# A change to a kernel

A Trainium2 kernel in raw Bass. Each change is traced through the code before it is run; then its result is given, and at the end why.

## The inputs

From the reference program:

~~~python
D_MODEL = 1024
BATCH = 1
SEQ = 256
DEPTH = 2
EPS = 1e-6
D_FF = -(-8 * D_MODEL // (3 * 256)) * 256
POOL_WINDOWS = (2, 4, 8, 16)
POOL_WIDTH = D_MODEL // 2
POOL_GROUP = POOL_WIDTH // len(POOL_WINDOWS)
HGRN_HEADS = 4
HGRN_DK = 128
HGRN_DV = (D_MODEL // 2) // HGRN_HEADS
HGRN_CHUNK = 64
HGRN_KW = HGRN_HEADS * HGRN_DK
HGRN_VW = HGRN_HEADS * HGRN_DV
HYB_IN = POOL_WIDTH + 2 * HGRN_KW + 2 * HGRN_VW
HYB_OUT = POOL_WIDTH + HGRN_VW
DIL_GROUPS = ((128, 1), (512, 4), (2048, 16))
ATT_HEADS_PER_GROUP = 8
ATT_HEAD_DIM = 64
ATT_GROUP_WIDTH = ATT_HEADS_PER_GROUP * ATT_HEAD_DIM
N_ATT_HEADS = len(DIL_GROUPS) * ATT_HEADS_PER_GROUP
ATT_QKV = 3 * len(DIL_GROUPS) * ATT_GROUP_WIDTH
ATT_OUT = ATT_GROUP_WIDTH
REL_BUCKETS = 32
REL_MAX_DIST = 2048
N_HYB = (DEPTH + 1) // 2
N_ATT = DEPTH // 2
HEAD_DIM = 128
BLOCK = 128
GRID_W = 64
NEG_INF = -1e30
RET_HEADS = D_MODEL // 256
RET_DK = 128
RET_DV = 256
RET_CHUNK = 128
RET_THETA = 10000.0
SWA_KV_HEADS = 2
def setup_inputs(seed=0):
    out = dict(first_inputs(seed))
    for name, value in second_inputs(seed + 1).items():
        if name != "x":
            out[name + "_2"] = value
    return out
def setup_inputs(seed=0):
    import zlib
    import numpy as np
    out = dict(_drawn_inputs(seed))
    spreads = {}
    factors = {'ret_norm_2': 4.264,
     'swa_q_norm_2': 8.0,
     'swa_k_norm_2': 8.0,
     'swa_sink_2': 8.0,
     'ax_q_norm_2': 8.0,
     'ax_k_norm_2': 8.0}
    for name, (base, spread) in spreads.items():
        noise = np.random.default_rng([zlib.crc32(name.encode()), seed]).standard_normal(out[name].shape)
        drawn = base * np.exp(spread * noise) if base else spread * noise
        out[name] = __import__('jax').numpy.asarray(drawn.astype(out[name].dtype))
    for name, factor in factors.items():
        out[name] = (out[name] * factor).astype(out[name].dtype)
    return out
~~~

## The kernel

This version passes the check below. Parts that the changes do not touch are left out, as marked.

~~~python
from contextlib import ExitStack
import concourse.bass as bass
from concourse import mybir
F32 = mybir.dt.float32
F32R = mybir.dt.float32r
ALU = mybir.AluOpType
ACT = mybir.ActivationFunctionType
AX = mybir.AxisListType.X
P = 128
S = 256
D = 1024
KD = D // P
# ... lines 13 to 21 left out
HL = 4
NM = 8
DG, DH, DE = 3, 8, 64
DIL_SCALE = DE ** -0.5
HEAD_SCALE = P ** -0.5
VLEN_DIL, VLEN_SWA = 384, 512
PHASES = [("hyb_in", 10), ("hyb_out", 4), ("ffn0", 3 * NG1), ("qkv", 18), ("att_out", 2), ("ffn1", 3 * NG1),
          ("even_in", 18), ("even_out", 8), ("mlp0", 2 * NG2), ("odd_in", 6), ("odd_out", 4), ("mlp1", 2 * NG2)]
FIRST, _n = {}, 0
# ... lines 31 to 37 stand in the diff
    FIRST[_name] = _n
    _n += _k
LOADS = _n
HALVES = 2 * LOADS
BLOCK0 = {"hyb_in": 0, "qkv": 5, "even_in": 14, "odd_in": 23}
# ... lines 43 to 50 left out
lb_done att_zero gg_zero cols_in const_in wrow_in0 wrow_in1 grow_in sil_c ada_in0 ada_in1 ada_in2 ada_in3 ada_step ada_used gates_sum gates_ready x_in
raw_in0 raw_in1 raw_in2 raw_in3 raw_in4 raw_in5 hi_ready lo_ready pe_used y_bank
ssq_y mean_y root_y y_gated x_ready x_half ssq_x mean_x root_x xn_ready diag_ready mod_ready turned h32_ready hhi_ready hlo_ready
proj_free
gate_sum val_sum gate_ready hid_ready hhid_hi hhid_lo
msum mrelu mhid mhid_hi mhid_lo
band_in lb_step lb_act pool_d pool_dc pool_y pool_yc
# ... lines 58 to 66 left out
def program(nc, t):
    with ExitStack() as ctx:
# ... lines 69 to 72 left out
        def sb(stack, name, shape, dt=F32):
            return stack.enter_context(nc.sbuf_tensor(name, shape, dt))
        ps = ctx.enter_context(nc.psum_tensor("ps", [P, 8, 512], F32))
# ... lines 76 to 79 left out
        x = sb(ctx, "x", [P, 2, D])
        hboth = sb(ctx, "hboth", [P, 2, KD, S], F32R)
# ... lines 82 to 84 left out
        ident = sb(ctx, "ident", [P, P])
        ones = sb(ctx, "ones", [P, P])
        scol = sb(ctx, "scol", [P, 8, KD])
        shcol = sb(ctx, "shcol", [P, 8, KD])
        sc = sb(ctx, "sc", [P, KD])
        stat = sb(ctx, "stat", [P, 16])
        small = sb(ctx, "small", [P, 6, 16])
        diag = sb(ctx, "diag", [P, P])
        with ExitStack() as first:
            ada_ring = sb(first, "ada_ring", [P, 4, D])
            acc_a = sb(first, "acc_a", [P, D])
            scrow = sb(first, "scrow", [P, D])
            gg = sb(first, "gg", [P, 2, D])
            grow = sb(first, "grow", [P, D])
# ... lines 99 to 104 stand in the diff
            with ExitStack() as r:
                sb(r, "skew1", [P, 8])
                tmp1 = sb(r, "tmp1", [P, 2, 512])
                hid1 = sb(r, "hid1", [P, 2, 512])
                acc_b = sb(r, "acc_b", [P, 2 * 512])
                hidhi1 = sb(r, "hidhi1", [P, 2, 512], F32R)
                hidlo1 = sb(r, "hidlo1", [P, 2, 512], F32R)
            with ExitStack() as r:
                f1 = sb(r, "f1", [P, 12, S])
# ... lines 114 to 125 stand in the diff
                tok2 = sb(r, "tok2", [P, 2, 1536])
                dbias = sb(r, "dbias", [P, 2, DG, S])
                prob2 = sb(r, "prob2", [P, 2, 2, 9 * P])
        with ExitStack() as r:
            xn2 = sb(r, "xn2", [P, 2, D])
# ... lines 131 to 160 left out
        def flat(bank, n=2):
            return ps[:, bank:bank + n, :].rearrange("p a b -> p (a b)")
# ... lines 163 to 170 left out
        def bcast(ap, n):
            return ap.unsqueeze(1).to_broadcast([ap.shape[0], n, ap.shape[1]])
# ... lines 173 to 203 left out
        def splits_after(j, k):
            if j == 0:
                return [(k + 1) // 2] if k in (1, 3, 5) else []
            at = (3, 7) if j % 2 == 0 else (7, 7)
# ... lines 208 to 260 left out
        HYB = [("A", 0, 0), ("B", 1024, 4), ("B", 512, 0), ("A", 1536, 512), ("B", 2048, 8)]
# ... lines 262 to 269 left out
        def _(sp):
            def ring_free(at):
                if at - RAW in ADA_AT:
                    sp.wait_ge(s["ada_used"], ADA_AT.index(at - RAW) + 1)
                elif at >= RAW:
                    sp.wait_ge(s["lo_ready"], 2 * HYB_AT.index(at - RAW) + 2)
# ... lines 276 to 287 left out
            def load(n, it, src):
                ap, k = src
                if isinstance(it, int) and max(EARLY, len(HYB_AT)) <= n < FIRST["ffn0"]:
                    sp.wait_ge(s["lo_ready"], 2 * (n - EARLY) + 2)
                if isinstance(it, int) and n < RAW + len(HYB_AT):
                    ring_free(ring(n))
                else:
                    sp.wait_ge(s["lo_ready"], 2 * (n - RAW) + 2 + 12 * it)
                dst = raw[:, slot(n), :].rearrange("p (k n) -> p k n", k=k)
                sp.dma_start(dst, ap).then_inc(raw_in[slot(n)], 16)
            def proj(n, w, blocks, it=0, step=0):
                for b, (_, col0, _) in enumerate(blocks):
                    for kh in range(2):
                        load(n + 2 * b + kh, it, src_cols(w, col0 + step * it, kh))
            def swiglu(n, layer):
# ... lines 303 to 305 left out
                with sp.Fori(0, (NG1 - 1) // 2) as i:
# ... lines 307 to 311 left out
            def mlp(n, layer, iters):
                wi, wo = up2[layer], down2[layer]
                load(n, 0, src_up(wi, 0))
                with sp.Fori(0, iters) as i:
                    for j in range(3):
                        load(n + 1 + 2 * j, i, src_up(wi, (3 * i + j + 1) * GW))
                        load(n + 2 + 2 * j, i, src_down(wo, (3 * i + j) * GW))
                for g in range(3 * iters, NG2):
# ... lines 320 to 332 stand in the diff
            sp.wait_ge(ada_in[3], 16 * 5)
            swiglu(FIRST["ffn0"], 0)
            with sp.Fori(0, 2) as i:
                proj(FIRST["qkv"], t["att_w_qkv"][0], QKV_B, i, 1536)
            proj(FIRST["qkv"] + 12, t["att_w_qkv"][0], QKV_A)
# ... lines 338 to 340 left out
            proj(FIRST["even_in"], t["w_in_even_2"][0], EVEN)
# ... lines 342 to 345 left out
            proj(FIRST["odd_in"] + 1, t["w_in_odd_2"][0], ODD_Q)
# ... lines 347 to 350 left out
            for i, (tt, c) in enumerate(((0, slice(0, 512)), (0, slice(512, D)), (1, slice(0, 512)),
                                         (1, slice(512, 768)), (1, slice(768, D)))):
                sp.wait_ge(s["x_ready"], 4 * 7 + i + 1)
                sp.dma_start(t["out"][0, tt * P:(tt + 1) * P, c], x[:, tt, c]).then_inc(s["out_done"], 16)
            sp.wait_ge(s["out_done"], 16 * 5)
        @block.gpsimd
        def _(pool):
# ... lines 358 to 361 left out
            def gate_rows(j, ks):
                for k in ks:
                    ada_load(GATE_ITEMS[j] + k, t["ada_w"][j // 2, j % 2][k * P:(k + 1) * P, 2 * D:])
# ... lines 365 to 367 left out
            def bias_row(j):
                if j < 2:
                    pool.wait_ge(s["gg_zero"], 1)
                    pool.dma_start(gg[0:1, j, :], row_of(t["ada_b"][j // 2, j % 2, 2 * D:], D)[0:1, :]) \
                        .then_inc(s[f"wrow_in{j}"], 16)
                    return
                pool.dma_start(gg[:, j % 2, :], row_of(t["ada_b"][j // 2, j % 2, 2 * D:], D)) \
                    .then_inc(s[f"wrow_in{j % 2}"], 16)
            def gain_row(j):
                if j:
                    pool.wait_ge(s["gates_ready"], j)
                pool.dma_start(grow[:, :], row_of(t["norm_post"][j // 2, j % 2], D)).then_inc(s["grow_in"], 16)
            pool.memset(att1[:, :, :], 0.0).then_inc(s["att_zero"], 1)
# ... lines 381 to 387 stand in the diff
            gate_rows(1, range(4))
            gain_row(1)
            gate_rows(1, range(4, 8))
            mod_rows(2, range(16))
# ... lines 392 to 402 left out
            pool.wait_ge(s["vec_out"], 32)
# ... lines 404 to 406 left out
                src = bass.AP(t["vec_dil"].tensor, t["vec_dil"].offset + h * VLEN_DIL,
                              [[1, P], [DH * VLEN_DIL, DG], [1, S]])
# ... lines 409 to 417 left out
                src = bass.AP(t["vec_swa"].tensor, t["vec_swa"].offset + h * VLEN_SWA, [[1, P], [1, 3 * P]])
# ... lines 419 to 423 left out
        def _(act):
            A = nc.scalar
            def split(H, it=0):
                if isinstance(it, int) and H >= HALVES:
                    return
                n, h = H // 2, H % 2
                if h == 0:
                    act.wait_ge(raw_in[slot(n)], in_count(n) + 16 * it)
                if H >= 4:
                    act.wait_ge(s["pe_used"], H - 3 + 12 * it)
                A.copy(whi[:, H % 4, :], raw[:, slot(n), h * HALF:(h + 1) * HALF]).then_inc(s["hi_ready"], 1)
            def evac(b, done, kind, dst, f, tok, it=0, per=0):
                act.wait_ge(s["pe_used"], done + 12 * it)
                pair = pair_of(b)
                if kind == "B":
                    out = f[:, bass.ds(dst + per * it, 4), :].rearrange("p a (i t) -> p a i t", i=2)
                    A.copy(out, unpaired(flat(pair), 4)).then_inc(s["proj_free"], 1)
                elif kind == "A":
                    A.copy(tok[:, :, dst:dst + 512].rearrange("p a (i t) -> p a i t", i=2),
                           unpaired(flat(pair), 2)).then_inc(s["proj_free"], 1)
                else:
                    A.copy(f[:, dst[0]:dst[0] + 2, :].rearrange("p a (i t) -> p a i t", i=2),
                           unpaired(ps[:, pair, :], 2))
                    A.copy(tok[:, :, dst[1]:dst[1] + 256].rearrange("p a (i t) -> p a i t", i=2),
                           unpaired(ps[:, pair + 1, :], 2)) \
                        .then_inc(s["proj_free"], 1)
            def proj(name, blocks, f, tok, at=0, it=0, per=0, last=None):
                for b, (kind, _, dst) in enumerate(blocks):
                    for q in range(4):
                        if b == last and q == 3:
                            evac(BLOCK0[name] + at + b, 2 * FIRST[name] + 4 * (at + b + 1), kind, dst, f, tok, it, per)
                        split(2 * (FIRST[name] + 2 * (at + b)) + 4 + q, it)
                    if b != last:
                        evac(BLOCK0[name] + at + b, 2 * FIRST[name] + 4 * (at + b + 1), kind, dst, f, tok, it, per)
# ... lines 458 to 460 left out
            def rsqrt(dst, src, scale, sem_ln, n_ln, sem_r):
                A.activation(dst, src, ACT.Ln, bias=eps[:, 0:1], scale=scale).then_inc(sem_ln, 1)
                act.wait_ge(sem_ln, n_ln)
                A.activation(dst, dst, ACT.Exp, scale=-0.5).then_inc(sem_r, 1)
            def tables(name):
                A.preload_act_table_set(name)
            LN_EXP, SILU = "natural_log_exp_and_others", "silu_and_others"
            eps = small[:, 5, 0:1]
            small_n = [0]
            def square_y(p, i):
                c = slice((i % 2) * 512, (i % 2 + 1) * 512)
                y_ready(act, p, i)
                A.activation(xn_of(p)[0][:, i // 2, c], ps[:, 4 + i, :], ACT.Square,
                             accum_out=stat[:, i:i + 1]).then_inc(s["ssq_y"], 1)
            def square_x(j, i):
# ... lines 476 to 479 left out
                else:
                    act.wait_ge(s["x_ready"], 4 * (j - 1) + i + 1) if j else act.wait_ge(s["x_in"], 16)
                A.activation(xn_of(j)[0][:, i // 2, c], x[:, i // 2, c], ACT.Square,
                             accum_out=stat[:, 4 + i:5 + i]).then_inc(s["ssq_x"], 1)
            def root(dst, half, total, sem_mean, n, sem_root):
                act.wait_ge(s[sem_mean], n)
                small_n[0] += 1
                A.activation(dst, half, ACT.Ln, bias=total, scale=1.0 / D).then_inc(s["act_step"], 1)
                act.wait_ge(s["act_step"], small_n[0])
                A.activation(dst, dst, ACT.Exp, scale=-0.5).then_inc(s[sem_root], 1)
            def root_y(p, tt):
                act.wait_ge(s["ssq_y"], 4 * p + 2 * tt + 2)
                root(small[:, 5, 1 + tt:2 + tt], stat[:, 2 * tt + 1:2 * tt + 2], small[:, 5, 5 + tt:6 + tt],
                     "mean_y", 2 * p + tt + 1, "root_y")
# ... lines 494 to 500 stand in the diff
                    square_y(j - 1, 1)
                    root_y(j - 1, 0)
                    square_y(j - 1, 2)
                    if j != 3:
                        square_x(j, 0)
                    square_y(j - 1, 3)
                    root_y(j - 1, 1)
                    if j == 3:
                        square_x(j, 0)
                else:
                    square_x(j, 0)
                square_x(j, 1)
                root_x(j, 0)
                square_x(j, 2)
                square_x(j, 3)
                root_x(j, 1)
            def pre(j):
                if j < 4:
                    act.wait_ge(s["mod_ready"], KD + j)
                for k in range(KD):
                    if j < 4 and k % 2:
                        act.wait_ge(s["h32_ready"], 4 * (j - 1) + k // 2 + 1)
                        A.copy(hhi[:, k, :], h32_slot(j, k)).then_inc(s["hhi_ready"], 1)
                    elif j < 4:
# ... lines 525 to 527 left out
                        A.activation(h32_slot(j, k), turned_ps(j, k), ACT.Identity, bias=shcol[:, j, k:k + 1],
                                     scale=scol[:, j, k:k + 1])
                        A.activation(hhi[:, k, :], turned_ps(j, k), ACT.Identity, bias=shcol[:, j, k:k + 1],
                                     scale=scol[:, j, k:k + 1]).then_inc(s["hhi_ready"], 1)
                    else:
                        act.wait_ge(s["turned"], 8 * j + bank_last(j, k) + 1)
                        A.activation(hhi[:, k, :], turned_ps(j, k), ACT.Copy,
                                     scale=scol[:, j, k:k + 1]).then_inc(s["hhi_ready"], 1)
                    for H in splits_after(j, k):
                        split(H)
            def swiglu(n, call):
                H0, G = 2 * n, NG1 * call
                def body(g, it=0, before=range(2), after=range(2, 6)):
# ... lines 541 to 550 left out
                    A.copy(hidhi1[:, g % 2, :], hid1[:, g % 2, :]).then_inc(s["hhid_hi"], 1)
# ... lines 552 to 564 left out
            def swiglu_summed(n):
# ... lines 566 to 569 left out
                def high(g, it=0):
# ... lines 571 to 573 left out
                    A.copy(hidhi1[:, g % 2, :], hid1[:, g % 2, :]).then_inc(s["hhid_hi"], 1)
# ... lines 575 to 602 left out
            def mlp(n, call, iters):
                H0, G = 2 * n, NG2 * call
                def body(g, it=0, splits=range(4)):
# ... lines 606 to 611 left out
                    A.activation(hid2[:, g % 3, :], tmp2[:, g % 3, :], ACT.Square).then_inc(s["mhid"], 1)
                    A.activation(hidhi2[:, g % 3, :], tmp2[:, g % 3, :], ACT.Square).then_inc(s["mhid_hi"], 1)
# ... lines 614 to 618 left out
                    body(g)
                with act.Fori(1, iters) as i:
                    for g in range(3):
                        body(g, i)
# ... lines 623 to 649 stand in the diff
                if k >= 4:
                    act.wait_ge(s["hlo_ready"], k - 3)
                A.activation(h32_slot(0, k), turned_ps(0, k), ACT.Identity, bias=shcol[:, 0, k:k + 1],
# ... lines 653 to 692 stand in the diff
                             scale=col("pool_scale", g)).then_inc(s["pool_yc"], 1)
            def level_copies(lv):
                (q4, k4), (qn, kn), _ = hgrn_level(lv)
                act.wait_ge(s["hg_prep"], 2)
# ... lines 697 to 700 left out
                A.copy(qn[:, :, 0, :], q4[:, :, 0, :])
                A.copy(kn[:, :, 1, :], k4[:, :, 1, :]).then_inc(s["hg_copied"], 1)
            def merge_blocks(lv):
# ... lines 704 to 706 left out
                scores = flat(hgrn_bank(lv)).rearrange("p (a b) -> p a b", a=8)
                for i in range(P // (2 * m)):
                    r, c = slice(2 * m * i, 2 * m * i + m), slice(2 * m * i + m, 2 * m * (i + 1))
                    ins = A.copy(att1[r, :, c], scores[r, :, c])
                ins.then_inc(s["hg_merged"], 1)
# ... lines 712 to 725 left out
            act.wait_ge(s["hg_scores"], NM + 1)
            A.copy(att1o[:, :, :].rearrange("p a b -> p (a b)"), ps[:, 2, :]).then_inc(s["hg_merged"], 1)
            act.wait_ge(s["proj_free"], 5)
            A.activation(fl[:, 2048:3072], fl[:, 2048:3072], ACT.Silu).then_inc(s["sig_ready"], 1)
# ... lines 730 to 755 left out
            def dl_exp(p, hd, tt):
                a, n, k = (0, 768, 4 * p + 2 * hd) if tt else (768, 384, 4 * p + 2 * hd + 1)
                act.wait_ge(s["dl_z"], k + 1)
                A.activation(prob2[:, p % 2, hd, a:a + n], prob2[:, p % 2, hd, a:a + n], ACT.Exp, scale=-1.0,
                             bias=small[:, 0, k:k + 1], accum_out=small[:, 1, k:k + 1]).then_inc(s["dl_e"], 1)
            def dl_copy(p, i):
                j0, j1 = dl_unit(i)
                act.wait_ge(s["dl_t"], 5 * p + i + 1)
                A.copy(pt2[:, j0 * P:j1 * P], dl_turned(p, i)).then_inc(s["dl_tc"], 1)
            def dl_hi(p):
                act.wait_ge(s["dl_y"], p + 1)
                A.copy(hhi[:, p, :], yd).then_inc(s["dl_yhi"], 1)
# ... lines 768 to 803 left out
            def sw_square(i):
                act.wait_ge(s["proj_free"], 15 + (i + 1) // 2)
# ... lines 806 to 814 left out
            def sw_khi(i):
                act.wait_ge(s["nr_done"], i + 1)
                A.copy(qkhi[:, i, :], f3l[:, SWA_CHUNKS[i]:SWA_CHUNKS[i] + 512]).then_inc(s["qkv_hi"], 1)
            def sw_exp(h):
                act.wait_ge(s["sw_z"], 2 * h + 2)
                for u in range(2):
                    p = prob3[:, h % 3, u * S:(u + 1) * S]
                    A.activation(p, p, ACT.Exp, scale=-1.0, bias=small[:, 0, 2 * h + u:2 * h + u + 1],
                                 accum_out=small[:, 1, 2 * h + u:2 * h + u + 1]).then_inc(s["sw_e"], 1)
                A.activation(small[:, 3, 2 * h:2 * h + 2], small[:, 0, 2 * h:2 * h + 2], ACT.Exp,
                             bias=sinkt[:, h:h + 1]).then_inc(s["sw_sink"], 1)
            def sw_copy(h):
# ... lines 827 to 829 left out
                A.copy(pt3[:, h % 2, :], ps[:, 2, :]).then_inc(s["sw_tc"], 1)
            def sw_yhi(i):
                act.wait_ge(s["sw_o"], 2 * i + 2)
                A.copy(yhi3[:, 2 * i:2 * i + 2, :].rearrange("p a b -> p (a b)"), ps[:, 3, :]).then_inc(s["sw_hi"], 1)
# ... lines 834 to 836 left out
            def ret_square(h):
# ... lines 838 to 840 left out
                A.activation(sq3[:, h % 2, :], ps[:, 2, :], ACT.Square).then_inc(s["rt_sq"], 1)
# ... lines 842 to 859 left out
            A.activation(lgam[:, 2, :], lgam[:, 1, :], ACT.Exp).then_inc(s["act_step"], 1)
            small_n[0] += 1
            act.wait_ge(s["act_step"], small_n[0])
            A.activation(lgam[:, 3, :], lgam[:, 2, :], ACT.Ln, bias=1.0).then_inc(s["dec_ready"], 1)
# ... lines 864 to 987 left out
            def ax_exp(h):
# ... lines 989 to 991 left out
                for u in range(2):
                    A.activation(prob3[:, h % 3, u * S:(u + 1) * S], ps[:, h % 2, u * S:(u + 1) * S], ACT.Exp,
                                 bias=small[:, 0, 2 * h + u:2 * h + u + 1],
                                 accum_out=small[:, 1, 2 * h + u:2 * h + u + 1]).then_inc(s["ax_e"], 1)
# ... lines 996 to 1073 left out
        def _(dve):
            V = nc.vector
            steps = [0]
            def link(ins):
                steps[0] += 1
                ins.then_inc(s["dve_step"], 1)
                dve.wait_ge(s["dve_step"], steps[0])
            def split(H, it=0):
                if isinstance(it, int) and H >= HALVES:
                    return
                n, h = H // 2, H % 2
                dve.wait_ge(s["hi_ready"], H + 1 + 12 * it)
                V.tensor_tensor(wlo[:, H % 4, :], raw[:, slot(n), h * HALF:(h + 1) * HALF],
                                whi[:, H % 4, :].bitcast(F32), ALU.subtract).then_inc(s["lo_ready"], 1)
# ... lines 1088 to 1090 left out
            def gate_items(j, acc, ks):
                for k in ks:
                    l = GATE_ITEMS[j] + k
                    row = ada_landed(l)
                    if k == 0 and j < 2:
                        dve.wait_ge(s[f"wrow_in{j}"], 16)
                        ins = V.scalar_tensor_tensor(out=acc[:, :], in0=row, scalar=sc[:, k:k + 1], in1=gg[:, j, :],
                                                     op0=ALU.mult, op1=ALU.add)
                    elif k == 0:
                        ins = V.tensor_scalar(acc[:, :], row, sc[:, k:k + 1], None, ALU.mult)
                    else:
                        dve.wait_ge(s["ada_step"], l)
                        ins = V.scalar_tensor_tensor(out=acc[:, :], in0=row, scalar=sc[:, k:k + 1], in1=acc[:, :],
                                                     op0=ALU.mult, op1=ALU.add)
                    ins.then_inc(s["ada_step"], 1)
# ... lines 1106 to 1109 left out
            def col_items(j, cs):
                for c in cs:
                    l = COL_ITEMS[j] + c
                    weighted_row(ada_landed(l), j, c).then_inc(s["ada_step"], 1)
                    if c == 15:
                        dve.wait_ge(s["ada_step"], l + 1)
                        V.tensor_tensor(scol[:, j, :], scol[:, j, :], col("g_pre", 8 * j, 8), ALU.mult) \
                            .then_inc(s["mod_ready"], 1)
            def first_chunk(k):
                at = ADA_AT[k]
# ... lines 1120 to 1151 left out
            def mean_x(j, tt):
                dve.wait_ge(s["ssq_x"], 4 * j + 2 * tt + 1)
                V.tensor_scalar(small[:, 5, 7 + tt:8 + tt], stat[:, 4 + 2 * tt:5 + 2 * tt], 1.0 / D, EPS, ALU.mult,
                                ALU.add).then_inc(s["mean_x"], 1)
# ... lines 1156 to 1179 left out
            def total_x(j):
# ... lines 1181 to 1183 left out
                V.tensor_tensor_reduce(out=xn_of(j)[0][:, 1, 768:D], in0=x[:, 1, 768:D], in1=x[:, 1, 768:D],
                                       scale=1.0 / D, scalar=stat[:, 8:9], op0=ALU.mult, op1=ALU.add,
                                       accum_out=small[:, 5, 8:9]).then_inc(s["mean_x"], 1)
# ... lines 1187 to 1196 left out
            def scaled_x(j):
                dve.wait_ge(s["root_x"], 2 * j + 1)
                V.tensor_scalar(xn_of(j)[0][:, 0, :], x[:, 0, :], r_x[:, 0:1], None, ALU.mult) \
                    .then_inc(s["xn_ready"], 1)
            def scaled_diag(j, tt):
                dve.wait_ge(s["root_x"], 2 * j + tt + 1)
                V.tensor_scalar(diag[:, :], ident[:, :], r_x[:, tt:tt + 1], None, ALU.mult) \
                    .then_inc(s["diag_ready"], 1)
            def scaled_x1(j):
                dve.wait_ge(s["root_x"], 2 * j + 2)
# ... lines 1207 to 1241 left out
            def pre(j):
# ... lines 1243 to 1248 left out
                if j < 4:
                    dve.wait_ge(s["mod_ready"], KD + j)
# ... lines 1251 to 1265 left out
            def proj(name, blocks, at=0, it=0):
                for b in range(len(blocks)):
                    for q in range(4):
                        split(2 * (FIRST[name] + 2 * (at + b)) + 4 + q, it)
# ... lines 1270 to 1381 left out
                    for g in range(3):
                        body(g, i)
                for g in range(3 * iters, NG2):
                    body(g, 0, SPLITS.get(g, range(4)))
# ... lines 1386 to 1414 stand in the diff
                first_low(k)
            lbt = small[:, 4, :]
            dve.wait_ge(s["lb_act"], 1)
            link(V.reciprocal(lbt[:, 0:4], stat[:, 12:16]))
            link(V.tensor_tensor(lbt[:, 4:8], stat[:, 12:16], lbt[:, 0:4], ALU.mult))
            link(V.tensor_tensor(lbt[:, 0:4], lbt[:, 4:8], lbt[:, 4:8], ALU.subtract))
            link(V.tensor_scalar(lbt[:, 0:4], lbt[:, 0:4], 0.0, None, ALU.max))
            V.tensor_scalar(lbt[:, 4:8], lbt[:, 0:4], -1.0, 1.0, ALU.mult, ALU.add).then_inc(s["lb_done"], 1)
            QG = bandqk[:, 0:1024]
# ... lines 1424 to 1437 stand in the diff
            tot = [fl[:, 1024:2048], tot2[:, :]]
            def merge(lv):
                dve.wait_ge(s["hg_scores"], lv + 1)
                if lv:
# ... lines 1442 to 1447 stand in the diff
            def level(lv):
                (q4, k4), (qn, kn), nb = hgrn_level(lv)
                m = 2 ** lv // 2
                if lv == 1:
                    dve.wait_ge(s["hg_prep"], 2)
# ... lines 1453 to 1458 left out
                V.tensor_tensor(qn[:, :, 1, :], q4[:, :, 1, :], t3[:, :, 0:1].to_broadcast([P, nb, m]), ALU.mult)
                V.tensor_tensor(kn[:, :, 0, :], k4[:, :, 0, :], t3[:, :, 1:2].to_broadcast([P, nb, m]), ALU.mult)
# ... lines 1461 to 1480 left out
            dve.wait_ge(s["sig_ready"], 4)
            for c in range(2):
# ... lines 1483 to 1487 left out
                V.tensor_tensor(yv, yv, fl[:, 2048 + 512 * c:2560 + 512 * c], ALU.mult).then_inc(s["hg_fin"], 1)
# ... lines 1489 to 1512 left out
            def dl_scores(p, hd):
# ... lines 1514 to 1518 left out
                for tt, a, n in ((1, 0, 768), (0, 768, 384)):
# ... lines 1520 to 1524 left out
                    V.tensor_tensor_reduce(out=out.rearrange("p (g s) -> p g s", g=DG), in0=src, in1=win,
                                           scale=-DIL_SCALE, scalar=3.0e38, op0=ALU.add, op1=ALU.min,
                                           accum_out=small[:, 0, k:k + 1]).then_inc(s["dl_z"], 1)
# ... lines 1528 to 1531 left out
            def dl_rcp(p):
                dve.wait_ge(s["dl_e"], 4 * p + 4)
                V.reciprocal(small[:, 2, 4 * p:4 * p + 4], small[:, 1, 4 * p:4 * p + 4]).then_inc(s["dl_r"], 1)
# ... lines 1535 to 1586 left out
            def sw_scores(h):
# ... lines 1588 to 1592 left out
                for u in range(2):
                    win = bass.AP(full.tensor, full.offset + 3 * P - 1 - u * P, [list(full.ap[0]), [-1, S]])
                    V.tensor_tensor_reduce(out=prob3[:, h % 3, u * S:(u + 1) * S], in0=ps[:, h % 2, u * S:(u + 1) * S],
                                           in1=win, scale=-1.0, scalar=nsink[:, h:h + 1], op0=ALU.add, op1=ALU.min,
                                           accum_out=small[:, 0, 2 * h + u:2 * h + u + 1]).then_inc(s["sw_z"], 1)
            def sw_divide(h):
# ... lines 1599 to 1603 left out
                for u in range(2):
                    p = prob3[:, h % 3, u * S:(u + 1) * S]
                    ins = V.tensor_scalar(p, p, small[:, 4, 2 * h + u:2 * h + u + 1], None, ALU.mult)
                ins.then_inc(s["sw_pn"], 1)
# ... lines 1608 to 1620 left out
            def ret_rope(u):
                f = f3l[:, S * u:S * (u + 1)]
                c, r = rs3[:, 0, 0:S], rs3[:, 1, 0:S]
                dve.wait_ge(s["proj_free"], 18 + u // 4)
# ... lines 1625 to 1797 left out
            def ax_divide(h):
                dve.wait_ge(s["ax_e"], 2 * h + 2)
                link(V.reciprocal(small[:, 4, 2 * h:2 * h + 2], small[:, 1, 2 * h:2 * h + 2]))
                for u in range(2):
                    p = prob3[:, h % 3, u * S:(u + 1) * S]
                    ins = V.tensor_scalar(p, p, small[:, 4, 2 * h + u:2 * h + u + 1], None, ALU.mult)
# ... lines 1804 to 1872 left out
        def _(pe):
            def mm(out, lhsT, rhs, first=True, last=True):
                return pe.matmul(out, lhsT, rhs, start=first, stop=last, skip_group_check=True)
# ... lines 1876 to 1889 left out
            def proj(name, blocks, at=0, it=0, j=None):
                for i, (kind, _, _) in enumerate(blocks):
                    b = BLOCK0[name] + at + i
                    pair = pair_of(b)
                    H0 = 2 * (FIRST[name] + 2 * (at + i))
                    if b >= 3:
                        pe.wait_ge(s["proj_free"], free_for(b) + 3 * it)
                    for h in range(4):
                        proj_half(kind, pair, H0 + h, h, it, j if i == 0 else None)
# ... lines 1899 to 1997 left out
            def turn(j, warm=0):
# ... lines 1999 to 2009 left out
                if j < 4:
                    pe.wait_ge(s["diag_ready"], j + 1)
                    for k in range(KD):
                        mm(turned_ps(j, k)[:, P:S], x[:, 1, k * P:(k + 1) * P], diag[:, :]).then_inc(s["turned"], 1)
# ... lines 2014 to 2066 left out
            def mlp(n, call, j, iters):
# ... lines 2068 to 2083 left out
                with pe.Fori(1, iters) as i:
                    for g in range(3):
                        body(g, i)
                for g in range(3 * iters, NG2):
# ... lines 2088 to 2094 stand in the diff
                for tt in range(2):
                    ts = slice(tt * P, (tt + 1) * P)
                    three(ps[:, tt, :], hhi[:, k, ts], hlo[:, k, ts], paired(wh[:, 0, :]), paired(wl[:, 0, :]),
                          k == 0, k == KD - 1)
                for ft in range(4):
                    c = slice(ft * P, (ft + 1) * P)
                    m = three(ps[:, 2 + ft // 2, (ft % 2) * S:(ft % 2 + 1) * S], wh[:, 1, c], wl[:, 1, c],
                              paired(hhi[:, k, :]), paired(hlo[:, k, :]), k == 0 and ft % 2 == 0,
                              k == KD - 1 and ft % 2 == 1)
# ... lines 2104 to 2134 stand in the diff
                           bandqk[:, (i * 4 + g) * S:(i * 4 + g + 1) * S], i == 0, i == 1)
            m.then_inc(s["pool_d"], 1)
            for h in range(2, 4):
                proj_half(HYB[2][0], pair_of(2), 4 * 2 + h, h)
            qs = f1[:, 0:4, :].rearrange("p a b -> p (a b)")
            def level_scores(lv):
                QG, KR = hgrn_factors(lv)
                bank = hgrn_bank(lv)
                if lv == 0:
                    pe.wait_ge(s["hg_prep"], 1)
                    pe.wait_ge(s["sig_ready"], 3)
                if lv == 1:
                    pe.wait_ge(s["hg_prep"], 2)
                    pe.wait_ge(s["pool_yc"], 4)
                if lv == NM - 1:
                    pe.wait_ge(s["proj_free"], 4)
                elif lv > 1:
# ... lines 2152 to 2159 left out
            for i in range(8):
                b = 3 + i // 4
                if i % 4 == 0:
                    pe.wait_ge(s["proj_free"], b - 2)
                proj_half(HYB[b][0], 2 * (b % 3), 2 * FIRST["hyb_in"] + 12 + i, i % 4)
                if i == 0:
                    pe.wait_ge(s["pool_dc"], 1)
# ... lines 2167 to 2171 left out
            pe.wait_ge(s["proj_free"], 5)
            pe.wait_ge(s["hg_step"], NM - 1)
            pe.wait_ge(s["hg_copied"], NM - 1)
# ... lines 2175 to 2211 left out
            pe.wait_ge(s["proj_free"], 12)
# ... lines 2213 to 2229 left out
            def dl_turn(p, i):
                n = 5 * p + i
                pe.wait_ge(s["dl_e"], 4 * p + (2 if i < 2 else 4))
                if n < 2:
                    pe.wait_ge(s["proj_free"], 14 if n else 10)
# ... lines 2235 to 2271 left out
            pe.wait_ge(s["proj_free"], 11)
            for q in range(4):
                proj_half("A", pair_of(13), HV + q, q)
                if q == 1:
                    pe.wait_ge(s["proj_free"], 13)
# ... lines 2277 to 2312 left out
            def even_half(b, q):
                if q == 0:
                    pe.wait_ge(s["proj_free"], free_for(14 + b))
                proj_half(EVEN[b][0], pair_of(14 + b), HE + 4 * b + q, q)
            def sw_sums(i):
# ... lines 2318 to 2322 left out
                mm(ps[:, SWA_SSQ_BANK[i], :], ones[:, :], sq3[:, i % 2, :]).then_inc(s["nr_ssq"], 1)
# ... lines 2324 to 2598 left out
def constants():
# ... lines 2600 to 2609 left out
    masks = [a == b] + [(a // (2 * m) == b // (2 * m)) & (a // m % 2 == 0) & (b // m % 2 == 1)
                        for m in (1, 2, 4, 8, 16, 32, 64)]
    out["masks"] = np.stack(masks, 1).astype(f)
    voh = np.zeros((33, 3 * VLEN_DIL + VLEN_SWA), f)
    voh[32] = NEG
# ... lines 2615 to 2652 left out
def layout(v):
# ... lines 2654 to 2666 left out
    tables = np.concatenate([np.asarray(v["rel_bias"]), np.asarray(v["t5_table_2"])], 1)
    vtab = np.concatenate([tables, np.ones((1, 32), tables.dtype)], 0)
# ... lines 2669 to 2674 left out
def kernel(**inputs):
# ... lines 2676 to 2686 left out
    t["vec_dil"] = nc.dram_tensor("vec_dil", (DG, DH, VLEN_DIL), F32).ap()
    t["vec_swa"] = nc.dram_tensor("vec_swa", (8, VLEN_SWA), F32).ap()
# ... lines 2689 to 2691 left out
~~~

## The check

Each version is built for the chip and then run in the instruction-level simulator with its race detector on. The run must end, and the outputs must be finite and agree with the reference within bounds. A version can fail by a data race, a semaphore race, a deadlock, NaN or inf, wrong values, a read of memory that it has not written, or a refusal by the build. The simulator fills memory that was never written with NaN and refuses most reads of bytes that still belong to an earlier tile.

## Change 1, to the kernel above

~~~diff
--- before.py
+++ after.py
@@ -31,7 +31,7 @@
 ADA_FIRST = 8
 ADA_AT = (0, 2, 3, 5, 6, 8, 9, 11)
 HYB_AT = (1, 4, 7, 10)
-ROW_STEP = 4
+ROW_STEP = 1
 GATE_ITEMS, COL_ITEMS = (0, 24, 48, 72), (None, 8, 32, 56)
 EARLY = 3
 for _name, _k in PHASES:
@@ -99,6 +99,7 @@
             with ExitStack() as r:
                 xn1 = sb(r, "xn1", [P, 2, D])
                 h321 = sb(r, "h321", [P, 2, 512])
+                sb(r, "past_poolw", [P, 26 * 256])
                 vtab = sb(r, "vtab", [33, 24 + 8])
                 voh = sb(r, "voh", [33, 3 * VLEN_DIL + VLEN_SWA])
                 vrow = sb(r, "vrow", [8, 3 * VLEN_DIL + VLEN_SWA])
@@ -114,12 +115,12 @@
                 tok1 = sb(r, "tok1", [P, 2, 1024])
                 bandqk = sb(r, "bandqk", [P, 2048])
                 att1 = sb(r, "att1", [P, 8, P])
+                masks = sb(r, "masks", [P, NM, P])
+                poolw = sb(r, "poolw", [P, 4, P])
                 att1o = sb(r, "att1o", [P, 4, P])
                 tot2 = sb(r, "tot2", [P, 512])
-                masks = sb(r, "masks", [P, NM, P])
                 pooled = sb(r, "pooled", [P, 4, S])
                 sq1 = sb(r, "sq1", [P, 4, S])
-                poolw = sb(r, "poolw", [P, 4, P])
                 y1 = sb(r, "y1", [P, 8, S])
             with ExitStack() as r:
                 f2 = sb(r, "f2", [P, 24, S])
@@ -320,13 +321,14 @@
                     if g + 1 < NG2:
                         load(n + 1 + 2 * g, 0, src_up(wi, (g + 1) * GW))
                     load(n + min(2 + 2 * g, 2 * NG2 - 1), 0, src_down(wo, g * GW))
-            sp.dma_start(voh[:, :], t["voh"]).then_inc(s["const_in"], 16)
             sp.dma_start(x[:, :, :], t["x"][0].rearrange("(t p) n -> p t n", p=P)).then_inc(s["x_in"], 16)
             for at in range(ADA_FIRST + len(HYB_AT)):
                 if at in ADA_AT:
                     load_mod(ADA_AT.index(at))
                 else:
                     load_both(HYB_AT.index(at))
+                if at == 2:
+                    sp.dma_start(voh[:, :], t["voh"]).then_inc(s["const_in"], 16)
             proj(FIRST["hyb_in"] + 4, t["hyb_w_in"][0], HYB[2:])
             for c in range(4):
                 load(FIRST["hyb_out"] + c, 0, src_down(t["hyb_w_out"][0], c * 2 * P))
@@ -381,7 +383,7 @@
             pool.memset(gg[:, :, :], 0.0).then_inc(s["gg_zero"], 1)
             bias_row(0)
             bias_row(1)
-            pool.wait_ge(s["ada_used"], ADA_FIRST - 1)
+            pool.wait_ge(s["ada_used"], ADA_FIRST)
             gate_rows(0, range(8))
             gain_row(0)
             mod_rows(1, range(16))
@@ -494,7 +496,7 @@
             def root_x(j, tt):
                 act.wait_ge(s["ssq_x"], 4 * j + 2 * tt + 2)
                 root(small[:, 5, 3 + tt:4 + tt], stat[:, 5 + 2 * tt:6 + 2 * tt], small[:, 5, 7 + tt:8 + tt],
-                     "mean_x", 2 * j + tt + 1, "root_x")
+                     "mean_x", 2 * (j - 1) + tt + 1, "root_x")
             def norms(j):
                 if j in (1, 2, 3, 4):
                     square_y(j - 1, 0)
@@ -623,27 +625,34 @@
                 for g in range(3 * iters, NG2):
                     body(g, 0, SPLITS.get(g, range(4)))
             act.dma_start(cols[:, :], t["cols"]).then_inc(s["cols_in"], 16)
-            act.dma_start(ident[:, :], t["ident"]).then_inc(s["const_in"], 16)
+            act.dma_start(ident[:, :], t["ident"]).then_inc(s["cols_in"], 16)
             act.dma_start(vtab[:, :], t["vtab"]).then_inc(s["const_in"], 16)
-            act.wait_ge(s["cols_in"], 16)
+            act.wait_ge(s["cols_in"], 32)
             A.activation(sc[:, :], col("c", 0, 8), ACT.Silu).then_inc(s["sil_c"], 1)
             tables(LN_EXP)
             act.wait_ge(s["one_ready"], 1)
-            norms(0)
+            act.wait_ge(s["x_in"], 16)
+            for tt in range(2):
+                r = small[:, 5, 3 + tt:4 + tt]
+                A.activation(xn1[:, tt, :], x[:, tt, :], ACT.Square, accum_out=stat[:, 4 + tt:5 + tt]) \
+                    .then_inc(s["ssq_x"], 2)
+                act.wait_ge(s["ssq_x"], 2 * tt + 2)
+                rsqrt(r, stat[:, 4 + tt:5 + tt], 1.0 / D, s["act_step"], tt + 1, s["root_x"])
+            small_n[0] += 2
             act.wait_ge(s["root_x"], 2)
-            act.wait_ge(s["ssq_x"], 4)
             A.activation(xn1[:, 1, :], x[:, 1, :], ACT.Copy, scale=small[:, 5, 4:5]).then_inc(s["diag_ready"], 1)
-            act.wait_ge(s["vec_dil_c"], 4)
-            act.dma_start(t["vec_dil"].rearrange("g h n -> h g n"),
-                          vrow[:, 0:3 * VLEN_DIL].rearrange("h (g n) -> h g n", g=3)).then_inc(s["vec_out"], 16)
-            act.dma_start(t["vec_swa"], vrow[:, 3 * VLEN_DIL:]).then_inc(s["vec_out"], 16)
+            def table_row(g):
+                act.wait_ge(s["vec_dil"], 3 + g)
+                A.activation(vrow[:, g * VLEN_DIL:(g + 1) * VLEN_DIL], ps[0:8, 4 + g % 2, 0:VLEN_DIL], ACT.Copy,
+                             scale=1.0 / DIL_SCALE).then_inc(s["vec_dil_c"], 1)
             for k in range(KD):
                 split(k)
-                if k == 3:
-                    act.wait_ge(s["vec_out"], 32)
+                if k == 5:
+                    table_row(0)
+                    table_row(1)
+                if k == 7:
                     act.dma_start(bandqk[:, :], t["band"]).then_inc(s["band_in"], 16)
                     act.dma_start(poolw[:, :, :], t["pool_w"][0].rearrange("g c d -> c g d")).then_inc(s["band_in"], 16)
-                    act.dma_start(masks[:, :, :], t["masks"]).then_inc(s["band_in"], 16)
                 if k == 0:
                     act.wait_ge(s["turned"], KD)
                 act.wait_ge(s["mod_ready"], k + 1)
@@ -653,40 +662,48 @@
                              scale=scol[:, 0, k:k + 1])
                 A.activation(hhi[:, k, :], turned_ps(0, k), ACT.Identity, bias=shcol[:, 0, k:k + 1],
                              scale=scol[:, 0, k:k + 1]).then_inc(s["hhi_ready"], 1)
+                if k == 6:
+                    table_row(2)
+                    act.wait_ge(s["vec_dil"], 3 + DG)
+                    A.copy(vrow[:, 3 * VLEN_DIL:], ps[0:8, 5, :]).then_inc(s["vec_dil_c"], 1)
+                    act.wait_ge(s["vec_dil_c"], 4)
+                    act.dma_start(t["vec_dil"].rearrange("g h n -> h g n"),
+                                  vrow[:, 0:3 * VLEN_DIL].rearrange("h (g n) -> h g n", g=3)).then_inc(s["vec_out"], 16)
+                    act.dma_start(t["vec_swa"], vrow[:, 3 * VLEN_DIL:]).then_inc(s["vec_out"], 16)
             act.wait_ge(s["lb_step"], 1)
             A.activation(stat[:, 12:16], stat[:, 8:12], ACT.Exp).then_inc(s["lb_act"], 1)
             fl = f1[:, :, :].rearrange("p a b -> p (a b)")
-            for b in range(3):
-                if b == 0:
-                    split(8)
-                    split(9)
-                    evac(0, KD, "A", HYB[0][2], f1, tok1)
-                elif b == 1:
-                    evac(1, KD, "B", HYB[1][2], f1, tok1)
-                    split(10)
-                    split(11)
-                else:
-                    proj("hyb_in", HYB[b:b + 1], f1, tok1, b)
-                if b == 1:
-                    act.wait_ge(s["proj_free"], 2)
-                    A.activation(sq1[:, :, :].rearrange("p a b -> p (a b)"), fl[:, 1024:2048], ACT.Sigmoid,
-                                 scale=-1.0).then_inc(s["sig_ready"], 1)
-                    act.wait_ge(s["sig_ready"], 1)
-                    A.activation(fl[:, 1024:2048], fl[:, 1024:2048], ACT.Sigmoid).then_inc(s["sig_ready"], 1)
-                    tables(SILU)
-                    act.wait_ge(s["pool_d"], 1)
-                    A.copy(pooled[:, :, :].rearrange("p a b -> p (a b)"), flat(6)).then_inc(s["pool_dc"], 1)
-                    act.wait_ge(s["lb_done"], 1)
-                    act.wait_ge(s["sig_ready"], 2)
-                    for h in range(HL):
-                        a = h * S
-                        A.activation(bandqk[:, 1024 + a:1024 + a + S], sq1[:, h, :], ACT.Copy,
-                                     scale=small[:, 4, 4 + h:5 + h])
-                        ins = A.activation(fl[:, 1024 + a:1024 + a + S], fl[:, 1024 + a:1024 + a + S], ACT.Identity,
-                                           bias=small[:, 4, h:h + 1], scale=small[:, 4, 4 + h:5 + h])
-                    ins.then_inc(s["hg_prep"], 1)
+            split(8)
+            split(9)
+            evac(0, KD, "A", HYB[0][2], f1, tok1)
+            act.dma_start(masks[:, :, :], t["masks"]).then_inc(s["cols_in"], 16)
+            evac(1, KD, "B", HYB[1][2], f1, tok1)
+            split(10)
+            split(11)
+            act.wait_ge(s["vec_out"], 32)
+            act.wait_ge(s["proj_free"], 2)
+            A.activation(sq1[:, :, :].rearrange("p a b -> p (a b)"), fl[:, 1024:2048], ACT.Sigmoid,
+                         scale=-1.0).then_inc(s["sig_ready"], 1)
+            split(12)
+            act.wait_ge(s["sig_ready"], 1)
+            A.activation(fl[:, 1024:2048], fl[:, 1024:2048], ACT.Sigmoid).then_inc(s["sig_ready"], 1)
+            tables(SILU)
+            split(13)
+            act.wait_ge(s["pool_d"], 1)
+            A.copy(pooled[:, :, :].rearrange("p a b -> p (a b)"), flat(6)).then_inc(s["pool_dc"], 1)
+            act.wait_ge(s["lb_done"], 1)
+            act.wait_ge(s["sig_ready"], 2)
+            for h in range(HL):
+                a = h * S
+                A.activation(bandqk[:, 1024 + a:1024 + a + S], sq1[:, h, :], ACT.Copy, scale=small[:, 4, 4 + h:5 + h])
+                ins = A.activation(fl[:, 1024 + a:1024 + a + S], fl[:, 1024 + a:1024 + a + S], ACT.Identity,
+                                   bias=small[:, 4, h:h + 1], scale=small[:, 4, 4 + h:5 + h])
+            ins.then_inc(s["hg_prep"], 1)
+            split(14)
+            evac(2, 2 * FIRST["hyb_in"] + 12, HYB[2][0], HYB[2][2], f1, tok1)
             act.wait_ge(s["proj_free"], 3)
             A.activation(fl[:, 0:1024], fl[:, 0:1024], ACT.Silu).then_inc(s["sig_ready"], 1)
+            split(15)
             act.wait_ge(s["pool_y"], 1)
             for g in range(4):
                 A.activation(y1[:, g, :], ps[:, 6 + g // 2, (g % 2) * S:(g % 2 + 1) * S], ACT.Copy,
@@ -1386,29 +1403,20 @@
             V.memset(ones[:, :], 1.0)
             V.memset(shcol[:, :, :], 0.0)
             V.memset(small[:, 5, :], EPS).then_inc(s["one_ready"], 1)
-            dve.wait_ge(s["cols_in"], 16)
+            dve.wait_ge(s["sil_c"], 1)
+            spread = h321[:, :, :].rearrange("p a b -> p (a b)").rearrange("p (k n) -> p k n", k=KD)
+            link(V.tensor_tensor(spread, bcast(ident[:, :], KD), sc[:, :].unsqueeze(2).to_broadcast([P, KD, P]),
+                                 ALU.mult))
             dve.wait_ge(s["one_ready"], 1)
             V.tensor_copy(scol[:, 4:8, :].rearrange("p a b -> p (a b)"), col("g_two", 0, 32))
             link(V.tensor_scalar(col("ax_q"), col("ax_q"), HEAD_SCALE, None, ALU.mult))
             link(V.tensor_scalar(col("swa_q"), col("swa_q"), HEAD_SCALE, None, ALU.mult))
             link(V.tensor_scalar(col("b_scale", 0, 32), col("b_scale", 0, 32), 1.0, None, ALU.add))
-            dve.wait_ge(s["sil_c"], 1)
-            dve.wait_ge(s["const_in"], 48)
-            spread = h321[:, :, :].rearrange("p a b -> p (a b)").rearrange("p (k n) -> p k n", k=KD)
-            link(V.tensor_tensor(spread, bcast(ident[:, :], KD), sc[:, :].unsqueeze(2).to_broadcast([P, KD, P]),
-                                 ALU.mult))
             V.tensor_tensor(stat[:, 8:12], col("lb", 0, 4), col("lb", 0, 4), ALU.subtract).then_inc(s["lb_step"], 1)
-            for g in range(DG):
-                dve.wait_ge(s["vec_dil"], g + 1)
-                V.tensor_scalar(vrow[:, g * VLEN_DIL:(g + 1) * VLEN_DIL], ps[0:8, g, 0:VLEN_DIL], 1.0 / DIL_SCALE,
-                                None, ALU.mult).then_inc(s["vec_dil_c"], 1)
-            dve.wait_ge(s["vec_dil"], DG + 1)
-            V.tensor_copy(vrow[:, 3 * VLEN_DIL:], ps[0:8, 3, :]).then_inc(s["vec_dil_c"], 1)
-            dve.wait_ge(s["vec_dil"], DG + 2)
-            V.tensor_copy(scrow[:, :], flat(6))
-            mean_x(0, 0)
+            for nh in range(2):
+                dve.wait_ge(s["vec_dil"], nh + 1)
+                V.tensor_copy(scrow[:, nh * 512:(nh + 1) * 512], ps[:, 6 + nh, :])
             scaled_x(0)
-            mean_x(0, 1)
             for k in range(KD):
                 first_chunk(k)
                 split(k)
@@ -1424,14 +1432,11 @@
             fl = f1[:, :, :].rearrange("p a b -> p (a b)")
             split(8)
             split(9)
-            gate_items(0, acc_a, range(4))
-            split(10)
-            split(11)
-            gate_items(0, acc_a, range(4, 8))
-            for q in range(4):
-                split(2 * (FIRST["hyb_in"] + 4) + 4 + q)
-                if q == 1:
-                    col_items(1, range(2))
+            for k in range(6):
+                gate_items(0, acc_a, (k,))
+                split(10 + k)
+            gate_items(0, acc_a, (6, 7))
+            col_items(1, range(2))
             dve.wait_ge(s["hg_prep"], 1)
             dve.wait_ge(s["sig_ready"], 3)
             V.tensor_tensor(QG, fl[:, 0:1024], fl[:, 1024:2048], ALU.mult).then_inc(s["hg_prep"], 1)
@@ -1442,6 +1447,7 @@
                     dve.wait_ge(s["hg_masked"], lv)
                 else:
                     dve.wait_ge(s["att_zero"], 1)
+                    dve.wait_ge(s["cols_in"], 48)
                 V.copy_predicated(att1[:, :, :], bcast(masks[:, lv, :].bitcast(mybir.dt.uint32), 8),
                                   flat(hgrn_bank(lv)).rearrange("p (a b) -> p a b", a=8)) \
                     .then_inc(s["hg_masked"], 1)
@@ -2088,7 +2094,7 @@
                     body(g)
             def warm_ones(n):
                 for _ in range(n):
-                    mm(ps[:, 4, 0:P], ones[:, :], ones[:, :])
+                    mm(ps[:, 0, 0:P], ones[:, :], ones[:, :])
             def first_tile(k):
                 wh, wl = half(k, 0, 2)
                 turned_in(0, k)
@@ -2104,31 +2110,37 @@
                 m.then_inc(s["pe_used"], 1)
             pe.wait_ge(s["one_ready"], 1)
             warm_ones(12)
-            pe.wait_ge(s["const_in"], 48)
-            for g in range(DG):
-                mm(ps[0:8, g, 0:VLEN_DIL], vtab[:, 8 * g:8 * g + 8], voh[:, g * VLEN_DIL:(g + 1) * VLEN_DIL]) \
-                    .then_inc(s["vec_dil"], 1)
-            mm(ps[0:8, 3, :], vtab[:, 24:32], voh[:, 3 * VLEN_DIL:]).then_inc(s["vec_dil"], 1)
             pe.wait_ge(s["dve_step"], ROW_STEP)
             spread = h321[:, :, :].rearrange("p a b -> p (a b)")
             for nh in range(2):
-                m = mm(ps[:, 6 + nh, :], ones[:, :], spread[:, nh * 512:(nh + 1) * 512])
-            m.then_inc(s["vec_dil"], 1)
-            warm_ones(6)
+                mm(ps[:, 6 + nh, :], ones[:, :], spread[:, nh * 512:(nh + 1) * 512]).then_inc(s["vec_dil"], 1)
+            warm_ones(5)
             pe.wait_ge(s["xn_ready"], 1)
             for k in range(KD):
                 pe.transpose(turned_ps(0, k)[:, 0:P], xn1[:, 0, k * P:(k + 1) * P], ident[:, :])
+            warm_ones(3)
             pe.wait_ge(s["diag_ready"], 1)
             for k in range(KD):
                 pe.transpose(turned_ps(0, k)[:, P:S], xn1[:, 1, k * P:(k + 1) * P], ident[:, :]) \
                     .then_inc(s["turned"], 1)
-            pe.wait_ge(s["vec_dil_c"], 4)
+            warm_ones(3)
             for k in range(KD):
                 first_tile(k)
+                if k == 3:
+                    pe.wait_ge(s["const_in"], 32)
+                    for g in range(2):
+                        mm(ps[0:8, 4 + g, 0:VLEN_DIL], vtab[:, 8 * g:8 * g + 8],
+                           voh[:, g * VLEN_DIL:(g + 1) * VLEN_DIL]).then_inc(s["vec_dil"], 1)
+                elif k == 5:
+                    pe.wait_ge(s["vec_dil_c"], 2)
+                    mm(ps[0:8, 4, 0:VLEN_DIL], vtab[:, 16:24], voh[:, 2 * VLEN_DIL:3 * VLEN_DIL]) \
+                        .then_inc(s["vec_dil"], 1)
+                    mm(ps[0:8, 5, :], vtab[:, 24:32], voh[:, 3 * VLEN_DIL:]).then_inc(s["vec_dil"], 1)
+            pe.wait_ge(s["vec_dil_c"], 4)
             for h in range(2):
                 proj_half(HYB[2][0], pair_of(2), 4 * 2 + h, h)
             pe.wait_ge(s["proj_free"], 1)
-            pe.wait_ge(s["band_in"], 48)
+            pe.wait_ge(s["band_in"], 32)
             for g in range(4):
                 for i in range(2):
                     m = mm(ps[:, 6 + g // 2, (g % 2) * S:(g % 2 + 1) * S], tok1[:, i, g * P:(g + 1) * P],
~~~

### Trace

1. The hunks in order.
- `ROW_STEP` goes 4→1.
- A pad `past_poolw` is added; `masks` and `poolw` move up.
- The `voh` load on SP moves after `at == 2`.
- Pool waits `ada_used` 8, not 7.
- `root_x` counts `mean_x` from `2 * (j - 1)`.
- ACT: `ident` counts on `cols_in`; the first norm is inline; table rows are copied by ACT inside the k loop; `masks` loads later on `cols_in`; splits 12..15 are interleaved.
- DVE: `spread` comes first; table copies and `mean_x(0, ...)` go; gate items are interleaved with splits; `merge` waits `cols_in` 48.
- PE: `warm_ones` uses bank 0; table matmuls go to banks 4 and 5 between first tiles; `band_in` is 32.

2. Overlays, in bytes from the common base. First scope: xn1 0–8192, h321 to 12288, pad 26*256*4 = 26624 to 38912, vtab to 39040, voh (1664 floats) to 45696, vrow to 52352. The f1 scope: f1 to 12288, tok1 to 20480, bandqk to 28672, att1 to 32768, masks to 36864, poolw to 38912, att1o to 40960, tot2 to 43008, pooled to 47104, sq1 to 51200, y1 to 59392. So tok1, bandqk, att1, masks and poolw lie wholly in the pad. The early band DMA at `k == 7` and the Pool memset of att1 touch no live bytes. The scope's peak does not rise above that of the f1 scope.

3. Do later tiles overwrite live tables? sq1, pooled and y1 overlap vrow; ACT holds `act.wait_ge(s["vec_out"], 32)` before writing sq1, the first of them. vtab and voh are last read by the PE matmul that brings `vec_dil` to 6, which ACT waits for before issuing the DMA. tot2 on DVE comes after `hg_prep` from ACT, so it is ordered too. f1 over xn1 and h321 is first written by `evac(1, KD, ...)`, after `pe_used` 8; the transposes precede those tiles on PE.

4. Start. `cols_in`: cols and ident make 32, and ACT waits 32, so both landed. The masks DMA is issued after that wait, so 48 needs all three. DVE waits `sil_c`, which follows the wait of 32, so ident, cols and sc are ready for `spread`. It is now the first `link`, so `dve_step` 1 matches `ROW_STEP = 1`. PE reads ident only after `xn_ready`, from DVE after `sil_c`. Any unseen wait on `cols_in` cannot be judged.

5. Inline norm. tt=0: Square adds 2 to `ssq_x`, wait 2; Ln adds `act_step` 1, wait 1; Exp adds `root_x` 1. tt=1: 4, 2, 2. `small_n` then is 2, so the next `root` waits for 3. `eps` is `small[:, 5, 0:1]`, set before `one_ready`, which ACT waits for. The total of 4 in `ssq_x` matches `4 * j + ...` for j=1. With no `mean_x` at j=0, the wait for j=1 is 1 and 2, matching the lowered formula. DVE overwrites `xn1[:, 0]` only after `root_x` 1, behind the Square; ACT overwrites its own half after `root_x` 2, behind `ssq_x` 4. Closed.

6. `vec_dil` by hand: spread halves 1, 2; g=0,1 give 3, 4; g=2 gives 5; the swa row gives 6. DVE waits 1 and 2. `table_row(g)` waits 3, 4, 5, then `3 + DG` is 6. `vec_dil_c`: 1, 2 at k=5, then 3, 4 at k=6. All agree. DVE reads bank 6 while PE writes bank 7, which the Trainium skill's PSUM page treats as separate banks.

7. Do the table matmuls collide in banks 4 and 5? `turned_ps` is left out; eight [P, 256] tiles need four banks, and the first tiles hold 0 to 3, so they are in 4 to 7. Likely k=0..3 are in banks 4 and 5. PE issues the tables after `first_tile(3)`, whose `turned_in(0, k)` should hold for hhi/hlo of k=3 (body unseen). ACT increments `hhi_ready` on its second read of turned, so bank 4 and 5 reads are over. ACT's later reads are of banks 6 and 7. Second round: PE waits `vec_dil_c` 2, after both ACT reads. Block 2 writes `pair_of(2)` = banks 4, 5 only after `vec_dil_c` 4. The `first_mm` clears of tables stay in their own banks, so the open groups in 0 to 3 survive. Warm matmuls in bank 0 precede k=0, which starts afresh.

8. Deadlock in the k loop? ACT at k=5 needs `vec_dil` 4, from PE after tile 3; tile 3 needs hi/lo of k=3, all issued by ACT before k=5 and by DVE without need of k=5. ACT's `split(5)` needs `pe_used` 2. PE at k=5 waits `vec_dil_c` 2, given before hhi of k=5 or after, never depending on tile 6. ACT at k=6, after hhi of 6, waits `vec_dil` 5 and 6, which follow tile 5. PE's `const_in` 32 needs vtab and voh; voh is issued after three SP items, all below RAW, needing no ring wait. No cycle.

9. ACT block 2. `split(12)` needs `pe_used` 9 and `split(13)` 10: PE gives both from H=8, 9 after `vec_dil_c` 4. Then `pool_d` needs `proj_free` 1 and `band_in` 32 (two DMAs, both counted). `split(14)` needs 11 and evac 12, which need DVE splits 10 and 11. DVE puts gate items 0 and 1 before those; they need Pool rows, released by `ada_used` 8. SP's ring waits reach `ADA_AT.index(11) + 1` = 8, so that count is attained, and it belongs to the first k loop. `split(15)` on DVE waits for ACT's, which needs only 12. `sig_ready` 3 still follows. `ada_step` order is still 0..7, then 8, 9. No cycle.

10. ACT overwrites the upper bandqk after `pool_d`, behind PE's reads. DVE reads masks behind `cols_in` 48 at level 0, and later levels follow on the same queue. `ACT.Copy` with an immediate scale from PSUM to vrow is legal on ScalarE. 1/DIL_SCALE matches the removed DVE multiply.

11. No fault appears. The riskiest access is the table matmuls into banks 4 and 5 over the turned tiles, closed by `first_tile(3)` and `pe.wait_ge(s["vec_dil_c"], 2)`, with `turned_ps` and `turned_in` left out. The forecast is a pass.

Verdict before the run: it passes the check (chance of passing: 80 in 100).

### Result

The version failed with a data race.

~~~text
RaceCondition: Single-core race (core 0)
READ(scrow) without proper synchronization with prior op WRITE(scrow) which is DVE instruction #10, but this READ is only synchronized with DVE instructions through #8.
Prior Instruction I-2894 : DVE TensorCopy wait:S[vec_dil]>=1 out=[dt.float32@scrow_set:[[1024, 128], [1, 512]]] in=[dt.float32@ps_set+3072:[[4096, 128], [1, 512]]] 
Current Instruction I-2900 : DVE TENSOR_TENSOR_REDUCE wait:S[raw_in0]>=16 out=[dt.float32@raw_set:[[12288, 128], [1, 1024]], dt.float32@shcol_set:[[64, 128], [1, 1]]] in=[dt.float32@raw_set:[[12288, 128], [1, 1024]], dt.float32@scrow_set:[[1024, 128], [1, 1024]], dt.float32@cols_set+40:[[157, 128], [1, 1]], 1] isa_opcode=174 verify=True op_name=TENSOR_TENSOR_REDUCE rd1_en=True subdim=0 shape=CustomDveShape.TTSS imm2=0.0 row=1 perf_max=0 stateful=False 
~~~

## Trying a fix

The message says that DVE instruction #10, the `tensor_copy` of the first half into `scrow` with `vec_dil` >= 1, may be unfinished when I-2900, the `raw_in0` reduction (likely issued by `first_chunk(0)`), reads all 1024 columns of `scrow`. DVE has observed its own completions only through #8. Neither half copy has an increment. Formerly `mean_x(0, 0)` followed the copy, ACT's `root_x` waited for that increment, and `scaled_x(0)` waited for `root_x`. Change 1 deleted both `mean_x(0, ...)` calls and made ACT compute the norm alone, so `root_x` no longer says anything about `scrow`. A repair must make DVE wait for both halves. `scaled_x(0)` comes after them and already raises `xn_ready`; waiting for 1 before the loop covers both copies and changes no counter.

~~~diff
--- before.py
+++ after.py
@@ -1418,4 +1418,5 @@
                 V.tensor_copy(scrow[:, nh * 512:(nh + 1) * 512], ps[:, 6 + nh, :])
             scaled_x(0)
+            dve.wait_ge(s["xn_ready"], 1)
             for k in range(KD):
                 first_chunk(k)
~~~

The increment of `scaled_x(0)` comes after both copies on DVE, so a wait for `xn_ready` 1 orders both halves of `scrow` before the first reduction. `scaled_x(0)` needs `root_x` 1, which ACT gives without DVE's loop, so no cycle arises. No count or space changes. The remaining risks are another order that the deleted `mean_x` calls supplied, and the left-out code behind the moved tables and the bank reuse, where a second race could have stayed hidden. Chance of passing: 80 in 100.

The patched version passed the check.

The run confirms that the new wait orders both `scrow` copies before their reader; the patched version was not run on a chip. It cures the fault by a real completion wait and keeps all of change 1. The reduction now also waits for `scaled_x(0)`, whose output it does not read. Using `link` on each copy would be another place. That `first_chunk(0)` issues the read was a guess at left-out lines.

## Why change 1 failed

The message shows the deciding rule: a Vector read needs a wait or an explicit drain that proves the earlier Vector write complete, and program order alone does not count. Before the change, the increment of `mean_x(0, 0)` came back to Vector through ACT and supplied that proof. FIFO order lets one later increment cover both copies.

On a chip, `scaled_x(0)` stands between; the Trainium skill's VectorE page measured that one intervening Vector operation removes such stale reads. So likely only the checker objects (not run).

The trace in hindsight. Step 6 counted rightly but stopped short. It checked the two `scrow` copies for their `vec_dil` waits and for banks 6 and 7. It never asked who reads `scrow` next, nor what proves the copies complete.

Step 5 had the clue and passed it by: "With no `mean_x` at j=0" was used only to recount `2 * (j - 1)`. The printed `rsqrt(r, ..., s["act_step"], tt + 1, s["root_x"])` waits on ACT's own counter alone, so the wait of `scaled_x` for `root_x` could no longer order Vector work after the memset that raises `one_ready`.

The copies carry no `then_inc` in the new code and `link` is not used there. The missing signal was visible before the run, although the code that reads `scrow` is left out. Step 11's "No fault appears" rests on this gap.

To carry over. When a change removes an engine's signal, as here by moving a statistic from Vector to ScalarE, check whether that signal, returned through another engine's semaphore, was also what ordered earlier unsignalled writes of the same engine before their readers.
